# A change to a kernel

A Trainium2 kernel in Tile for eight cores. Each change is traced through the code before it is run; then its result is given, and at the end why.

## The inputs

From the reference program:

~~~python
D_MODEL = 1024
BATCH = 1
SEQ = 512
DEPTH = 2
D_FF = 2816
LRU_WIDTH = 1024
LRU_HEADS = 4
LRU_HEAD_DIM = LRU_WIDTH // LRU_HEADS
LRU_CONV = 4
LRU_PAD = (2, 1)
LRU_C = 8.0
SC_WIDTH = 512
SC_CONV = 3
SC_PAD = (1, 1)
SGU_WIDTH = 512
SGU_HEADS = 4
SGU_HEAD_DIM = SGU_WIDTH // SGU_HEADS
CHUNK = 128
N_BRANCH = 3
EPS = 1e-6
_PART = (LRU_WIDTH, LRU_WIDTH, SC_WIDTH, SC_WIDTH, SC_WIDTH,
         SGU_WIDTH, SGU_WIDTH, N_BRANCH * D_MODEL)
D_IN = sum(_PART)
SPLIT_POINTS = tuple(int(p) for p in np.cumsum(_PART)[:-1])
kernel_name = "hybrid_rglru_shortconv_sgu_encoder"
_first_inputs = setup_float32
_narrow_inputs = setup_float32
~~~

The reference program's inputs, by name, type and shape, before any split over the cores:

~~~text
x: bfloat16 [1, 512, 1024]
ffn1_pre_g: bfloat16 [2, 1024]
ffn1_w_gate: bfloat16 [2, 1024, 2816]
ffn1_w_up: bfloat16 [2, 1024, 2816]
ffn1_w_down: bfloat16 [2, 2816, 1024]
ffn1_post_g: bfloat16 [2, 1024]
mix_pre_g: bfloat16 [2, 1024]
w_in: bfloat16 [2, 1024, 7680]
lru_conv_w: bfloat16 [2, 4, 1024]
lru_conv_b: bfloat16 [2, 1024]
lru_wa: bfloat16 [2, 2, 4, 256, 256]
lru_ba: bfloat16 [2, 2, 1024]
lru_wx: bfloat16 [2, 2, 4, 256, 256]
lru_bx: bfloat16 [2, 2, 1024]
lru_lambda: bfloat16 [2, 2, 1024]
lru_w_out: bfloat16 [2, 1024, 1024]
sc_conv_w: bfloat16 [2, 3, 512]
sc_w_out: bfloat16 [2, 512, 1024]
sgu_ln_g: bfloat16 [2, 512]
sgu_ln_b: bfloat16 [2, 512]
sgu_w_s: bfloat16 [2, 4, 128, 128]
sgu_b: bfloat16 [2, 4, 128]
sgu_w_out: bfloat16 [2, 512, 1024]
w_o: bfloat16 [2, 1024, 1024]
mix_post_g: bfloat16 [2, 1024]
ffn2_pre_g: bfloat16 [2, 1024]
ffn2_w_gate: bfloat16 [2, 1024, 2816]
ffn2_w_up: bfloat16 [2, 1024, 2816]
ffn2_w_down: bfloat16 [2, 2816, 1024]
ffn2_post_g: bfloat16 [2, 1024]
~~~

## The kernel

This version passes the check below.

~~~python
from concourse import mybir
import concourse.bass as bass
from concourse.masks import make_identity
FP = mybir.dt.float32
BF = mybir.dt.bfloat16
I32 = mybir.dt.int32
A = mybir.AluOpType
AF = mybir.ActivationFunctionType
AX = mybir.AxisListType.X
CORES = ("core_a", "core_b", "hbm")
GROUPS = [list(range(8))]
L, D, F, S = 2, 1024, 2816, 512
FS = F // 8
NCH, CH = 4, 128
T = CH // 8
EPS = 1e-6
def input_shard_spec():
    return {
        "ffn1_w_gate": (None, None, CORES),
        "ffn1_w_up": (None, None, CORES),
        "ffn1_w_down": (None, CORES, None),
        "ffn2_w_gate": (None, None, CORES),
        "ffn2_w_up": (None, None, CORES),
        "ffn2_w_down": (None, CORES, None),
        "lru_wa": (None, None, ("core_a", "core_b"), None, "hbm"),
        "lru_wx": (None, None, ("core_a", "core_b"), None, "hbm"),
        "lru_ba": (None, None, CORES),
        "lru_bx": (None, None, CORES),
        "lru_lambda": (None, None, CORES),
        "lru_w_out": (None, None, CORES),
        "sc_conv_w": (None, None, CORES),
        "sc_w_out": (None, None, CORES),
        "sgu_ln_g": (None, CORES),
        "sgu_ln_b": (None, CORES),
        "sgu_w_s": (None, ("core_a", "core_b"), None, None),
        "sgu_b": (None, ("core_a", "core_b"), None),
        "sgu_w_out": (None, None, CORES),
        "w_o": (None, CORES, None),
    }
def kernel(tc, ins, outs):
    nc = tc.nc
    V, SC, PE, GP, SY = nc.vector, nc.scalar, nc.tensor, nc.gpsimd, nc.sync
    pid = SY.partition_id()
    out = outs[0]
    with (
        tc.sbuf_pool(name="const", bufs=1) as cst,
        tc.sbuf_pool(name="wts", bufs=2) as wp,
        tc.sbuf_pool(name="act", bufs=1) as ap,
        tc.sbuf_pool(name="tmp", bufs=2) as tp,
        tc.psum_pool(name="ps", bufs=7) as ps,
        tc.psum_pool(name="pss", bufs=1) as pss,
    ):
        def bank(dt=FP, n=512):
            return ps.tile([128, n], dt, name="bank", tag="bank")
        x_in = []
        for c in range(NCH):
            t = ap.tile([128, D], BF, name=f"xin{c}", tag=f"recv{c}")
            SY.dma_start(out=t[:], in_=ins["x"][0, c * CH:(c + 1) * CH, :])
            x_in.append(t)
        xown = ap.tile([NCH * T, D], BF, name="xown", tag="xc")
        for c in range(NCH):
            SY.dma_start(out=xown[c * T:(c + 1) * T, :], in_=ins["x"][0, bass.ds(pid * T + c * CH, T), :])
        ident = cst.tile([128, 128], BF, name="ident")
        make_identity(nc, ident[:])
        ones = cst.tile([128, 128], BF, name="ones")
        V.memset(ones[:], 1.0 / D)
        one_row = cst.tile([1, 128], BF, name="one_row")
        V.memset(one_row[:], 1.0)
        gains = {}
        for n, mul in (("ffn1_pre_g", 1.0), ("ffn1_post_g", 0.5), ("mix_pre_g", 1.0), ("mix_post_g", 1.0),
                       ("ffn2_pre_g", 1.0), ("ffn2_post_g", 0.5)):
            raw = cst.tile([128, L, 8], BF, name=n + "_b")
            SC.dma_start(out=raw[:], in_=ins[n][:, :].rearrange("l (p k) -> p l k", p=128))
            if mul != 1.0:
                g = cst.tile([128, L, 8], FP, name=n)
                V.tensor_scalar(out=g[:], in0=raw[:], scalar1=mul, scalar2=None, op0=A.mult)
                raw = g
            gains[n] = raw
        def ffn_weights(l, which):
            wg = wp.tile([128, 8, 384], BF, name="wg", tag="wg")
            wu = wp.tile([128, 8, 384], BF, name="wu", tag="wu")
            wd = wp.tile([128, 3, D], BF, name="wd", tag="wd")
            for w, n in ((wg, "gate"), (wu, "up")):
                GP.memset(w[:, :, FS:384], 0.0)
                src = ins[f"{which}_w_{n}"][l].rearrange("(p k) f -> p k f", p=128)
                for h in range(2):
                    SY.dma_start(out=w[:, 4 * h:4 * h + 4, 0:FS], in_=src[:, 4 * h:4 * h + 4, :])
            GP.memset(wd[96:128, 2, :], 0.0)
            src = ins[f"{which}_w_down"][l]
            SY.dma_start(out=wd[:, 0:2, :], in_=src[0:256, :].rearrange("(j p) d -> p j d", p=128))
            SY.dma_start(out=wd[0:96, 2, :], in_=src[256:352, :])
            return wg, wu, wd
        OWN, OTH = pid * 128, (pid // 2) * 256 + (1 - pid % 2) * 128
        small = {}
        def load_small():
            with nc.allow_non_contiguous_dma(reason="small per-channel parameters"):
                t = cst.tile([128, L, 4, 2], BF, name="convw")
                for l in range(L):
                    for j, off in ((0, OWN), (1, OTH)):
                        SY.dma_start(out=t[:, l, :, j], in_=ins["lru_conv_w"][l][:, bass.ds(off, 128)].rearrange("k c -> c k"))
                small["convw"] = t
                t = cst.tile([128, L, 2], BF, name="convb")
                for j, off in ((0, OWN), (1, OTH)):
                    SY.dma_start(out=t[:, :, j], in_=ins["lru_conv_b"][:, bass.ds(off, 128)].rearrange("l c -> c l"))
                small["convb"] = t
                for n in ("lru_ba", "lru_bx", "lru_lambda"):
                    t = cst.tile([128, L, 2], BF, name=n)
                    SC.dma_start(out=t[:], in_=ins[n][:, :, :].rearrange("l r c -> c l r"))
                    small[n] = t
                t = cst.tile([128, L, 3], BF, name="scw")
                V.memset(t[:], 0.0)
                SC.dma_start(out=t[0:64], in_=ins["sc_conv_w"][:, :, :].rearrange("l k c -> c l k"))
                small["scw"] = t
            for n in ("sgu_ln_g", "sgu_ln_b"):
                t = cst.tile([128, L, 64], BF, name=n)
                SC.dma_start(out=t[:], in_=ins[n][:, :].partition_broadcast(128))
                small[n] = t
            t = cst.tile([128, L, 128], BF, name="wsr")
            SC.dma_start(out=t[:], in_=ins["sgu_w_s"][:, 0].rearrange("l p q -> p l q"))
            wst = cst.tile([128, L, 128], BF, name="wst")
            for l in range(L):
                pt = bank(BF, 128)
                PE.transpose(pt[:], t[:, l, :], ident[:])
                V.tensor_copy(out=wst[:, l, :], in_=pt[:])
            small["wst"] = wst
            t = cst.tile([1, L, 128], BF, name="sgub")
            SC.dma_start(out=t[:], in_=ins["sgu_b"][:, :, :].rearrange("l o p -> o l p"))
            small["sgub"] = t
            hb = cst.tile([128, 2, L, 2], FP, name="hb")
            V.tensor_scalar(out=hb[:, 0], in0=small["lru_ba"][:], scalar1=0.5, scalar2=None, op0=A.mult)
            V.tensor_scalar(out=hb[:, 1], in0=small["lru_bx"][:], scalar1=0.5, scalar2=None, op0=A.mult)
            small["hb"] = hb
            hc = cst.tile([128, 2, L, 2], FP, name="hc")
            sp = cst.tile([128, L, 2], FP, name="sp")
            SC.activation(sp[:], small["lru_lambda"][:], AF.Softplus, scale=-1.0)
            V.tensor_scalar(out=hc[:, 0], in0=sp[:], scalar1=4.0, scalar2=None, op0=A.mult)
            V.tensor_scalar(out=hc[:, 1], in0=sp[:], scalar1=-4.0, scalar2=None, op0=A.mult)
            small["hc"] = hc
            cb = cst.tile([128, L, 2], FP, name="cb")
            V.tensor_copy(out=cb[:], in_=small["convb"][:])
            small["cb"] = cb
            for l in range(L):
                dg = cst.tile([128, 2, 4, 128], BF, name=f"diag{l}")
                for j in range(2):
                    for k in range(4):
                        V.tensor_scalar(out=dg[:, j, k, :], in0=ident[:], scalar1=small["convw"][:, l, k, j:j + 1],
                                        scalar2=None, op0=A.mult)
                small[f"diag{l}"] = dg
                ds = cst.tile([128, 3, 128], BF, name=f"sdiag{l}")
                for k in range(3):
                    V.tensor_scalar(out=ds[:, k, :], in0=ident[:], scalar1=small["scw"][:, l, k:k + 1],
                                    scalar2=None, op0=A.mult)
                small[f"sdiag{l}"] = ds
        def mix_weights(l):
            src = ins["w_in"][l].rearrange("(p k) c -> p k c", p=128)
            w = {}
            def cols(name, parts):
                t = wp.tile([128, 8, 128], BF, name=name, tag=name)
                o = 0
                for off, n in parts:
                    SY.dma_start(out=t[:, :, o:o + n], in_=src[:, :, bass.ds(off, n)])
                    o += n
                w[name] = t
            cols("wx0", [(OWN + 1024, 128)])
            cols("wx1", [(OTH + 1024, 128)])
            cols("wP", [(pid * 64 + 2048, 64), (pid * 64 + 3584, 64)])
            cols("wQ", [(pid * 64 + 2560, 64), (pid * 64 + 4096, 64)])
            cols("wR", [(pid * 64 + 3072, 128)])
            cols("wG", [(OWN, 128)])
            t = wp.tile([128, 2, 2, 2, 128], BF, name="wrx", tag="wrx")
            for i, n in enumerate(("lru_wa", "lru_wx")):
                for r in range(2):
                    for kk, off in ((0, (pid % 2) * 128), (1, (1 - pid % 2) * 128)):
                        SY.dma_start(out=t[:, i, r, kk, :], in_=ins[n][l, r, 0][bass.ds(off, 128), :])
            w["wrx"] = t
            for b in range(3):
                cols(f"wm{b}", [(OWN + 4608 + b * 1024, 128)])
            t = wp.tile([128, 8, 128], BF, name="wla", tag="wla")
            SY.dma_start(out=t[:], in_=ins["lru_w_out"][l].rearrange("(r p) d -> p r d", p=128))
            w["wla"] = t
            t = wp.tile([128, 8, 128], BF, name="wbc", tag="wbc")
            SY.dma_start(out=t[0:64], in_=ins["sc_w_out"][l].rearrange("(r p) d -> p r d", p=64))
            SY.dma_start(out=t[64:128], in_=ins["sgu_w_out"][l].rearrange("(r p) d -> p r d", p=64))
            w["wbc"] = t
            t = wp.tile([128, D], BF, name="wo", tag="wo")
            SY.dma_start(out=t[:], in_=ins["w_o"][l])
            w["wo"] = t
            return w
        def rsqrt(x, n, tag):
            y = tp.tile([128, n], FP, name="rs_y", tag=f"rs_y{tag}")
            t = tp.tile([128, n], FP, name="rs_t", tag=f"rs_t{tag}")
            V.tensor_scalar(out=y[:].bitcast(I32), in0=x.bitcast(I32), scalar1=-0.5, scalar2=1597463007.0,
                            op0=A.mult, op1=A.add)
            for _ in range(2):
                V.scalar_tensor_tensor(out=t[:], in0=y[:], scalar=-0.5, in1=y[:], op0=A.mult, op1=A.mult)
                V.tensor_tensor(out=t[:], in0=t[:], in1=x, op=A.mult)
                V.scalar_tensor_tensor(out=y[:], in0=t[:], scalar=1.5, in1=y[:], op0=A.add, op1=A.mult)
            return y
        def bcast_tok(g):
            return g.unsqueeze(2).to_broadcast([128, 8, T])
        def exchange(kind, dst, src, stream, **kw):
            with tc.collective(replica_groups=GROUPS, shared_outs=[dst], sems=1, stream=stream) as cc:
                (recv,) = cc.sems
                n = cc.remote_dma_broadcast_einops(dst, src, remote_sem=recv, **kw)
                cc.wait_inc(recv, n, acquire=[dst])
        def mean_sq(v, tag):
            sq = tp.tile([128, 8, T], BF, name="sq", tag="sq" + tag)
            SC.activation(sq[:], v, AF.Square)
            ms = pss.tile([128, T], FP, name="ms", tag="ms")
            for k in range(8):
                PE.matmul(ms[:], lhsT=ones[:], rhs=sq[:, k, :], start=k == 0, stop=k == 7)
            xs = tp.tile([128, T], FP, name="msx", tag="msx" + tag)
            V.tensor_scalar(out=xs[:], in0=ms[:], scalar1=EPS, scalar2=None, op0=A.add)
            return rsqrt(xs[:], T, tag)
        xT = [None] * NCH
        def spread(c, acc, scale):
            send = ap.tile([128, 8, 8, T], BF, name=f"send{c}", tag=f"send{c}")
            recv = ap.tile([128, 8, 8 * T], BF, name=f"recv{c}", tag=f"recv{c}")
            for h in range(2):
                dst = send[:, :, 4 * h:4 * h + 4, :].rearrange("p s k t -> p k s t")
                srcp = acc[h][:].rearrange("p (k s t) -> p k s t", k=4, s=8)
                if h == 0:
                    SC.activation(dst, srcp, AF.Identity, scale=scale)
                else:
                    V.tensor_scalar(out=dst, in0=srcp, scalar1=scale, scalar2=None, op0=A.mult)
            exchange("a2a", recv[:], send[:].rearrange("p s k t -> p s (k t)"), f"c{c}", rearrange="R p S f -> S p R f")
            f = tp.tile([128, 8, T], FP, name="fsum", tag="fsum")
            V.tensor_reduce(out=f[:].rearrange("p k t -> p (k t)"), in_=recv[:].rearrange("p r f -> p f r"), op=A.add, axis=AX)
            return f
        def residual(c, f, gpost, gnext):
            rs = mean_sq(f[:], "a")
            sg = tp.tile([128, 8, T], FP, name="sg", tag="sg")
            V.tensor_tensor(out=sg[:], in0=f[:], in1=bcast_tok(gpost), op=A.mult)
            V.tensor_tensor(out=sg[:], in0=sg[:], in1=rs[:].unsqueeze(1).to_broadcast([128, 8, T]), op=A.mult)
            xn = ap.tile([128, 8, T], FP, name=f"xT{c}", tag=f"xT{c}", bufs=2)
            V.tensor_tensor(out=xn[:], in0=sg[:], in1=xT[c], op=A.add)
            xT[c] = xn[:]
            mine = ap.tile([128, 8, T], BF, name=f"mine{c}", tag=f"mine{c}")
            if gnext is None:
                V.tensor_copy(out=mine[:], in_=xn[:])
                pt = bank(BF, 1024)
                for k in range(8):
                    PE.transpose(pt[0:T, k * 128:(k + 1) * 128], mine[:, k, :], ident[:])
                row = ap.tile([T, D], BF, name=f"row{c}", tag=f"send{c}")
                SC.copy(row[:].rearrange("t (m k) -> t k m", k=8), pt[0:T, :].rearrange("t (k m) -> t k m", k=8))
                fin = ap.tile([T, 8, D], BF, name=f"fin{c}", tag="big", bufs=2)
                exchange("ag", fin[:], row[:], f"c{c}", repeat="R p f -> S p R f")
                SY.dma_start(out=out[0, c * CH:(c + 1) * CH, :].rearrange("(r t) d -> t r d", r=8), in_=fin[:])
                return None
            rs = mean_sq(xn[:], "b")
            xg = tp.tile([128, 8, T], FP, name="xg", tag="xg")
            V.tensor_tensor(out=xg[:], in0=xn[:], in1=bcast_tok(gnext), op=A.mult)
            V.tensor_tensor(out=mine[:], in0=xg[:], in1=rs[:].unsqueeze(1).to_broadcast([128, 8, T]), op=A.mult)
            every = ap.tile([128, 8, 8, T], BF, name=f"every{c}", tag=f"every{c}")
            exchange("ag", every[:].rearrange("p r k t -> p r (k t)"), mine[:].rearrange("p k t -> p (k t)"), f"c{c}",
                     repeat="R p f -> S p R f")
            return every
        def ffn(xn, w):
            wg, wu, wd = w
            pg, pu = bank(), bank()
            for p, wt in ((pg, wg), (pu, wu)):
                for j in range(3):
                    for k in range(8):
                        PE.matmul(p[:, j * CH:(j + 1) * CH], lhsT=wt[:, k, j * 128:(j + 1) * 128], rhs=xn[:, :, k, :],
                                  start=k == 0, stop=k == 7)
            sg = tp.tile([128, 3 * CH], BF, name="silu", tag="silu")
            SC.activation(sg[:], pg[:, 0:3 * CH], AF.Silu)
            h = tp.tile([128, 3, CH], BF, name="hT", tag="hT")
            V.tensor_tensor(out=h[:].rearrange("p j t -> p (j t)"), in0=pu[:, 0:3 * CH], in1=sg[:], op=A.mult)
            acc = (bank(), bank())
            for dt in range(8):
                for j in range(3):
                    PE.matmul(acc[dt // 4][:, (dt % 4) * CH:(dt % 4 + 1) * CH],
                              lhsT=wd[:, j, :].rearrange("p (m k) -> p k m", k=8)[:, dt, :], rhs=h[:, j, :],
                              start=j == 0, stop=j == 2)
            return acc
        def mixer(l, xn, w):
            xl = ap.tile([128, 2, S + 3], BF, name="xl", tag="xl")
            GP.memset(xl[:, :, 0:2], 0.0)
            GP.memset(xl[:, :, S + 2:S + 3], 0.0)
            gg = ap.tile([128, S], BF, name="gg", tag="gg")
            Pt = ap.tile([128, S], BF, name="Pt", tag="Pt")
            Qt = ap.tile([128, S], BF, name="Qt", tag="Qt")
            cx = ap.tile([128, S + 2], BF, name="cx", tag="cx")
            GP.memset(cx[:], 0.0)
            th = ap.tile([128, 3, S], BF, name="th", tag="th")
            vt = ap.tile([128, NCH, 64], FP, name="vt", tag="vt")
            st = ap.tile([128, NCH, 2], FP, name="st", tag="st")
            for c in range(NCH):
                s0, s1 = c * CH, (c + 1) * CH
                def proj(p, j, wn):
                    for k in range(8):
                        PE.matmul(p[:, j * CH:(j + 1) * CH], lhsT=w[wn][:, k, :], rhs=xn[c][:, :, k, :],
                                  start=k == 0, stop=k == 7)
                px = bank()
                proj(px, 0, "wx0")
                proj(px, 1, "wx1")
                V.tensor_copy(out=xl[:, :, 2 + s0:2 + s1], in_=px[:, 0:2 * CH].rearrange("p (j t) -> p j t", j=2))
                pg = bank()
                for j, n in enumerate(("wQ", "wP", "wR", "wG")):
                    proj(pg, j, n)
                SC.activation(Qt[64:128, s0:s1], pg[64:128, 0:CH], AF.Gelu_apprx_tanh)
                SC.activation(Pt[64:128, s0:s1], pg[64:128, CH:2 * CH], AF.Gelu_apprx_tanh)
                SC.activation(gg[:, s0:s1], pg[:, 3 * CH:4 * CH], AF.Gelu_apprx_tanh)
                V.tensor_copy(out=Qt[0:64, s0:s1], in_=pg[0:64, 0:CH])
                V.tensor_copy(out=Pt[0:64, s0:s1], in_=pg[0:64, CH:2 * CH])
                V.tensor_tensor(out=cx[0:64, 1 + s0:1 + s1], in0=pg[0:64, 2 * CH:3 * CH], in1=Qt[0:64, s0:s1], op=A.mult)
                pv = bank(BF, 128)
                PE.transpose(pv[:], Qt[:, s0:s1], ident[:])
                SC.activation(vt[:, c, :], pv[:, 64:128], AF.Identity, accum_out=st[:, c, 0:1])
                junk = tp.tile([128, 64], FP, name="junk", tag="junk")
                SC.activation(junk[:], vt[:, c, :], AF.Square, accum_out=st[:, c, 1:2])
                pm = bank()
                for b in range(3):
                    proj(pm, b, f"wm{b}")
                SC.activation(th[:, :, s0:s1], pm[:, 0:3 * CH].rearrange("p (b t) -> p b t", b=3), AF.Tanh, scale=0.5)
            stg = ap.tile([128, 8, NCH * 2], FP, name="stg", tag="stg")
            exchange("ag", stg[:], st[:].rearrange("p c s -> p (c s)"), "st", repeat="R p f -> S p R f")
            sm = tp.tile([128, NCH, 2], FP, name="sm", tag="sm")
            V.tensor_reduce(out=sm[:].rearrange("p c s -> p (c s)"), in_=stg[:].rearrange("p r f -> p f r"), op=A.add, axis=AX)
            V.tensor_scalar(out=sm[:], in0=sm[:], scalar1=1.0 / 512, scalar2=None, op0=A.mult)
            var = tp.tile([128, NCH], FP, name="var", tag="var")
            V.scalar_tensor_tensor(out=var[:], in0=sm[:, :, 0], scalar=-1.0, in1=sm[:, :, 0], op0=A.mult, op1=A.mult)
            V.tensor_tensor(out=var[:], in0=var[:], in1=sm[:, :, 1], op=A.add)
            V.tensor_scalar(out=var[:], in0=var[:], scalar1=0.0, scalar2=EPS, op0=A.max, op1=A.add)
            rs = rsqrt(var[:], NCH, "v")
            for c in range(NCH):
                V.tensor_scalar(out=vt[:, c, :], in0=vt[:, c, :], scalar1=sm[:, c, 0:1], scalar2=rs[:, c:c + 1],
                                op0=A.subtract, op1=A.mult)
            V.tensor_tensor(out=vt[:], in0=vt[:], in1=small["sgu_ln_g"][:, l].unsqueeze(1).to_broadcast([128, NCH, 64]), op=A.mult)
            vn = ap.tile([128, NCH, 128], BF, name="vn", tag="vn")
            GP.memset(vn[:, :, 0:64], 0.0)
            V.tensor_tensor(out=vn[:, :, 64:128], in0=vt[:], in1=small["sgu_ln_b"][:, l].unsqueeze(1).to_broadcast([128, NCH, 64]), op=A.add)
            pbc = ap.tile([128, S], BF, name="pbc", tag="pbc")
            pmx = bank()
            for c in range(NCH):
                PE.matmul(pmx[:, c * CH:(c + 1) * CH], lhsT=vn[:, c, :], rhs=small["wst"][:, l, :], start=True, stop=False)
                PE.matmul(pmx[:, c * CH:(c + 1) * CH], lhsT=one_row[:], rhs=small["sgub"][:, l, :], start=False, stop=True)
            V.tensor_tensor(out=pbc[64:128, :], in0=pmx[64:128, :], in1=Pt[64:128, :], op=A.mult)
            psc = bank()
            for k in range(3):
                PE.matmul(psc[:], lhsT=small[f"sdiag{l}"][:, k, :], rhs=cx[:, k:k + S], start=k == 0, stop=k == 2)
            V.tensor_tensor(out=pbc[0:64, :], in0=psc[0:64, :], in1=Pt[0:64, :], op=A.mult)
            pbcg = ap.tile([128, 8, S], BF, name="pbcg", tag="big", bufs=2)
            exchange("ag", pbcg[:], pbc[:], "bc", repeat="R p f -> S p R f")
            xc = ap.tile([128, 2, S], BF, name="xc", tag="xc")
            for j in range(2):
                pc = bank()
                for k in range(4):
                    PE.matmul(pc[:], lhsT=small[f"diag{l}"][:, j, k, :], rhs=xl[:, j, k:k + S], start=k == 0, stop=k == 3)
                SC.activation(xc[:, j, :], pc[:], AF.Identity, bias=small["cb"][:, l, j:j + 1])
            hs = []
            for r in range(2):
                zs = []
                for i in range(2):
                    pz = bank()
                    for kk in range(2):
                        PE.matmul(pz[:], lhsT=w["wrx"][:, i, r, kk, :], rhs=xc[:, kk, :], start=kk == 0, stop=kk == 1)
                    zt = tp.tile([128, S], FP, name="zt", tag=f"zt{i}")
                    SC.activation(zt[:], pz[:], AF.Tanh, scale=0.5, bias=small["hb"][:, i, l, r:r + 1])
                    zs.append(zt)
                ta, ti = zs
                at = tp.tile([128, S], FP, name="at", tag="at")
                SC.activation(at[:], ta[:], AF.Exp, scale=small["hc"][:, 1, l, r:r + 1], bias=small["hc"][:, 1, l, r:r + 1])
                tt = tp.tile([128, S], FP, name="tt", tag="tt")
                SC.activation(tt[:], ta[:], AF.Tanh, scale=small["hc"][:, 0, l, r:r + 1], bias=small["hc"][:, 0, l, r:r + 1])
                a2 = tp.tile([128, S], FP, name="a2", tag="a2")
                V.tensor_tensor(out=a2[:], in0=at[:], in1=at[:], op=A.mult)
                V.scalar_tensor_tensor(out=a2[:], in0=a2[:], scalar=1.0, in1=tt[:], op0=A.add, op1=A.mult)
                SC.activation(tt[:], a2[:], AF.Sqrt, scale=0.25)
                V.scalar_tensor_tensor(out=ti[:], in0=ti[:], scalar=1.0, in1=xc[:, 0, :], op0=A.add, op1=A.mult)
                V.tensor_tensor(out=ti[:], in0=ti[:], in1=tt[:], op=A.mult)
                h = tp.tile([128, S], FP, name="h", tag="h")
                o = slice(None) if r == 0 else slice(None, None, -1)
                V.tensor_tensor_scan(h[:, o], at[:, o], ti[:, o], 0.0, A.mult, A.add)
                hs.append(h)
            V.tensor_tensor(out=hs[0][:], in0=hs[0][:], in1=hs[1][:], op=A.add)
            pa = ap.tile([128, S], BF, name="pa", tag="pa")
            V.tensor_tensor(out=pa[:], in0=hs[0][:], in1=gg[:], op=A.mult)
            pag = ap.tile([128, 8, S], BF, name="pag", tag="big", bufs=2)
            exchange("ag", pag[:], pa[:], "a", repeat="R p f -> S p R f")
            yb, yc, ya = bank(), bank(), bank()
            for k in range(8):
                PE.matmul(yb[:], lhsT=w["wbc"][0:64, k, :], rhs=pbcg[0:64, k, :], start=k == 0, stop=k == 7)
            for k in range(8):
                PE.matmul(yc[:], lhsT=w["wbc"][64:128, k, :], rhs=pbcg[64:128, k, :], start=k == 0, stop=k == 7)
            for k in range(8):
                PE.matmul(ya[:], lhsT=w["wla"][:, k, :], rhs=pag[:, k, :], start=k == 0, stop=k == 7)
            mb = tp.tile([128, S], FP, name="mb", tag="zt0")
            mc = tp.tile([128, S], FP, name="mc", tag="zt1")
            V.scalar_tensor_tensor(out=mb[:], in0=th[:, 1, :], scalar=1.0, in1=yb[:], op0=A.add, op1=A.mult)
            V.scalar_tensor_tensor(out=mc[:], in0=th[:, 2, :], scalar=1.0, in1=yc[:], op0=A.add, op1=A.mult)
            V.tensor_tensor(out=mb[:], in0=mb[:], in1=mc[:], op=A.add)
            mm = ap.tile([128, S], BF, name="mm", tag="mm")
            ma = tp.tile([128, S], FP, name="ma", tag="a2")
            V.scalar_tensor_tensor(out=ma[:], in0=th[:, 0, :], scalar=1.0, in1=ya[:], op0=A.add, op1=A.mult)
            V.tensor_tensor(out=mm[:], in0=ma[:], in1=mb[:], op=A.add)
            res = []
            for c in range(NCH):
                acc = (bank(), bank())
                for dt in range(8):
                    PE.matmul(acc[dt // 4][:, (dt % 4) * CH:(dt % 4 + 1) * CH],
                              lhsT=w["wo"][:].rearrange("p (m k) -> p k m", k=8)[:, dt, :],
                              rhs=mm[:, c * CH:(c + 1) * CH], start=True, stop=True)
                res.append(spread(c, acc, 0.5))
            return res
        wf = ffn_weights(0, "ffn1")
        xn = []
        pT = bank(BF, 1024)
        for k in range(8):
            PE.transpose(pT[:, k * 64:(k + 1) * 64], xown[:].rearrange("t (m k) -> t k m", k=8)[:, k, :], ident[0:64, 0:64])
        for c in range(NCH):
            t = ap.tile([128, 8, T], FP, name=f"xT{c}", tag=f"xT{c}", bufs=2)
            V.tensor_copy(out=t[:], in_=pT[:, 0:512].rearrange("p (k c t) -> p k c t", k=8, c=NCH)[:, :, c, :])
            xT[c] = t[:]
        ss = cst.tile([128, NCH], FP, name="ss")
        for c in range(NCH):
            junk = tp.tile([128, D], BF, name="junkx", tag="at")
            SC.activation(junk[:], x_in[c][:], AF.Square, accum_out=ss[:, c:c + 1])
            V.tensor_scalar(out=ss[:, c:c + 1], in0=ss[:, c:c + 1], scalar1=1.0 / D, scalar2=EPS, op0=A.mult, op1=A.add)
            rs = rsqrt(ss[:, c:c + 1], 1, "x")
            xs = tp.tile([128, D], BF, name="xs", tag="tt")
            V.tensor_scalar(out=xs[:], in0=x_in[c][:], scalar1=rs[:], scalar2=None, op0=A.mult)
            pt = bank(BF, 1024)
            for k in range(8):
                PE.transpose(pt[:, k * 128:(k + 1) * 128], xs[:].rearrange("t (m k) -> t k m", k=8)[:, k, :], ident[:])
            every = ap.tile([128, 8, 8, T], BF, name=f"every{c}", tag=f"every{c}")
            for k in range(8):
                V.tensor_scalar(out=every[:, :, k, :], in0=pt[:, k * 128:(k + 1) * 128].rearrange("p (r t) -> p r t", r=8),
                                scalar1=gains["ffn1_pre_g"][:, 0, k:k + 1], scalar2=None, op0=A.mult)
            xn.append(every)
        for l in range(L):
            if l == 0:
                wm = mix_weights(0)
                load_small()
            nxt = []
            for c in range(NCH):
                f = spread(c, ffn(xn[c], wf), 1.0)
                nxt.append(residual(c, f, gains["ffn1_post_g"][:, l, :], gains["mix_pre_g"][:, l, :]))
            xn = nxt
            wf = ffn_weights(l, "ffn2")
            fs = mixer(l, xn, wm)
            xn = [residual(c, fs[c], gains["mix_post_g"][:, l, :], gains["ffn2_pre_g"][:, l, :]) for c in range(NCH)]
            if l + 1 < L:
                wm = mix_weights(l + 1)
                wf2 = ffn_weights(l + 1, "ffn1")
            nxt = []
            for c in range(NCH):
                f = spread(c, ffn(xn[c], wf), 1.0)
                nxt.append(residual(c, f, gains["ffn2_post_g"][:, l, :], gains["ffn1_pre_g"][:, l + 1, :] if l + 1 < L else None))
            xn = nxt
            if l + 1 < L:
                wf = wf2
~~~

## The check

Each version is built for the chip and then run in the instruction-level simulator with its race detector on. The run must end, and the outputs must be finite and agree with the reference within bounds. A version can fail by a data race, a semaphore race, a deadlock, NaN or inf, wrong values, a read of memory that it has not written, or a refusal by the build. The simulator fills memory that was never written with NaN and refuses most reads of bytes that still belong to an earlier tile. Tile gives a tile its slot at its first write; tiles of one tag take their slots in the order in which the code first writes them, while other ready work may be reordered; a deadlock over slots is found when the kernel is built. The race detector takes semaphore waits and drains, with what follows from them, as order. Queue order serves between TensorE's matmuls and transposes, except in the row-tile case below; on another engine it does not order a compute instruction's write after an earlier compute instruction's read, whatever the distance. It also counts as data races, when nothing orders them, two engines on one PSUM bank and 32-partition quadrant, reads included; two matmuls from different row tiles of one tiling mode into one bank and quadrant; and two Pool instructions in which different Q7 cores both read or both write the same 16 partitions, the cores being counted from each operand's start partition. A wait on an engine's compute instruction covers its earlier compute instructions. Most reads of SBUF or PSUM bytes last written under another tensor's name are refused, padding included.

## Change 1, to the kernel above

~~~diff
--- before.py
+++ after.py
@@ -14,6 +14,7 @@
 NCH, CH = 4, 128
 T = CH // 8
 EPS = 1e-6
+PACE = 2200
 def input_shard_spec():
     return {
         "ffn1_w_gate": (None, None, CORES),
@@ -52,14 +53,39 @@
     ):
         def bank(dt=FP, n=512):
             return ps.tile([128, n], dt, name="bank", tag="bank")
+        pending = []
+        meter = [0]
+        def load(*args, **kw):
+            pending.append((args, kw))
+        def release(after=None):
+            args, kw = pending.pop(0)
+            d = SY.dma_start(*args, **kw)
+            if after is not None:
+                tc.add_manual_dep(d.ins, after.ins.name, mybir.DependencyInfo(mybir.DependencyClass.Sync, mybir.DependencyReason.DATA),
+                                  reason="weight loads keep pace with the matmuls")
+        def flush():
+            while pending:
+                release()
+        def pace(inst, columns):
+            meter[0] += columns
+            while meter[0] >= PACE:
+                meter[0] -= PACE
+                if pending:
+                    release(inst)
+        def group(dst, pairs):
+            n = len(pairs)
+            for i, (lhsT, rhs) in enumerate(pairs):
+                inst = PE.matmul(dst, lhsT=lhsT, rhs=rhs, start=i == 0, stop=i == n - 1)
+            cols = 1
+            for d in dst.shape[1:]:
+                cols *= d
+            pace(inst, cols * n)
         x_in = []
         for c in range(NCH):
             t = ap.tile([128, D], BF, name=f"xin{c}", tag=f"recv{c}")
-            SY.dma_start(out=t[:], in_=ins["x"][0, c * CH:(c + 1) * CH, :])
             x_in.append(t)
-        xown = ap.tile([NCH * T, D], BF, name="xown", tag="xc")
-        for c in range(NCH):
-            SY.dma_start(out=xown[c * T:(c + 1) * T, :], in_=ins["x"][0, bass.ds(pid * T + c * CH, T), :])
+        def load_x(c):
+            load(out=x_in[c][:], in_=ins["x"][0, c * CH:(c + 1) * CH, :])
         ident = cst.tile([128, 128], BF, name="ident")
         make_identity(nc, ident[:])
         ones = cst.tile([128, 128], BF, name="ones")
@@ -76,6 +102,11 @@
                 V.tensor_scalar(out=g[:], in0=raw[:], scalar1=mul, scalar2=None, op0=A.mult)
                 raw = g
             gains[n] = raw
+            if n == "ffn1_pre_g":
+                gain_f = {}
+                g = cst.tile([128, L, 8], FP, name=n + "_f")
+                V.tensor_copy(out=g[:], in_=raw[:])
+                gain_f[n] = g
         def ffn_weights(l, which):
             wg = wp.tile([128, 8, 384], BF, name="wg", tag="wg")
             wu = wp.tile([128, 8, 384], BF, name="wu", tag="wu")
@@ -84,11 +115,12 @@
                 GP.memset(w[:, :, FS:384], 0.0)
                 src = ins[f"{which}_w_{n}"][l].rearrange("(p k) f -> p k f", p=128)
                 for h in range(2):
-                    SY.dma_start(out=w[:, 4 * h:4 * h + 4, 0:FS], in_=src[:, 4 * h:4 * h + 4, :])
+                    load(out=w[:, 4 * h:4 * h + 4, 0:FS], in_=src[:, 4 * h:4 * h + 4, :])
             GP.memset(wd[96:128, 2, :], 0.0)
             src = ins[f"{which}_w_down"][l]
-            SY.dma_start(out=wd[:, 0:2, :], in_=src[0:256, :].rearrange("(j p) d -> p j d", p=128))
-            SY.dma_start(out=wd[0:96, 2, :], in_=src[256:352, :])
+            for j in range(2):
+                load(out=wd[:, j, :], in_=src[j * 128:(j + 1) * 128, :])
+            load(out=wd[0:96, 2, :], in_=src[256:352, :])
             return wg, wu, wd
         OWN, OTH = pid * 128, (pid // 2) * 256 + (1 - pid % 2) * 128
         small = {}
@@ -158,7 +190,8 @@
                 t = wp.tile([128, 8, 128], BF, name=name, tag=name)
                 o = 0
                 for off, n in parts:
-                    SY.dma_start(out=t[:, :, o:o + n], in_=src[:, :, bass.ds(off, n)])
+                    for k in range(0, 8, 512 // n):
+                        load(out=t[:, k:k + 512 // n, o:o + n], in_=src[:, k:k + 512 // n, bass.ds(off, n)])
                     o += n
                 w[name] = t
             cols("wx0", [(OWN + 1024, 128)])
@@ -171,19 +204,20 @@
             for i, n in enumerate(("lru_wa", "lru_wx")):
                 for r in range(2):
                     for kk, off in ((0, (pid % 2) * 128), (1, (1 - pid % 2) * 128)):
-                        SY.dma_start(out=t[:, i, r, kk, :], in_=ins[n][l, r, 0][bass.ds(off, 128), :])
+                        load(out=t[:, i, r, kk, :], in_=ins[n][l, r, 0][bass.ds(off, 128), :])
             w["wrx"] = t
             for b in range(3):
                 cols(f"wm{b}", [(OWN + 4608 + b * 1024, 128)])
             t = wp.tile([128, 8, 128], BF, name="wla", tag="wla")
-            SY.dma_start(out=t[:], in_=ins["lru_w_out"][l].rearrange("(r p) d -> p r d", p=128))
+            for h in range(2):
+                load(out=t[:, 4 * h:4 * h + 4, :], in_=ins["lru_w_out"][l][h * 512:(h + 1) * 512].rearrange("(r p) d -> p r d", p=128))
             w["wla"] = t
             t = wp.tile([128, 8, 128], BF, name="wbc", tag="wbc")
-            SY.dma_start(out=t[0:64], in_=ins["sc_w_out"][l].rearrange("(r p) d -> p r d", p=64))
-            SY.dma_start(out=t[64:128], in_=ins["sgu_w_out"][l].rearrange("(r p) d -> p r d", p=64))
+            load(out=t[0:64], in_=ins["sc_w_out"][l].rearrange("(r p) d -> p r d", p=64))
+            load(out=t[64:128], in_=ins["sgu_w_out"][l].rearrange("(r p) d -> p r d", p=64))
             w["wbc"] = t
             t = wp.tile([128, D], BF, name="wo", tag="wo")
-            SY.dma_start(out=t[:], in_=ins["w_o"][l])
+            load(out=t[:], in_=ins["w_o"][l])
             w["wo"] = t
             return w
         def rsqrt(x, n, tag):
@@ -260,19 +294,15 @@
             pg, pu = bank(), bank()
             for p, wt in ((pg, wg), (pu, wu)):
                 for j in range(3):
-                    for k in range(8):
-                        PE.matmul(p[:, j * CH:(j + 1) * CH], lhsT=wt[:, k, j * 128:(j + 1) * 128], rhs=xn[:, :, k, :],
-                                  start=k == 0, stop=k == 7)
+                    group(p[:, j * CH:(j + 1) * CH], [(wt[:, k, j * 128:(j + 1) * 128], xn[:, :, k, :]) for k in range(8)])
             sg = tp.tile([128, 3 * CH], BF, name="silu", tag="silu")
             SC.activation(sg[:], pg[:, 0:3 * CH], AF.Silu)
             h = tp.tile([128, 3, CH], BF, name="hT", tag="hT")
             V.tensor_tensor(out=h[:].rearrange("p j t -> p (j t)"), in0=pu[:, 0:3 * CH], in1=sg[:], op=A.mult)
             acc = (bank(), bank())
             for dt in range(8):
-                for j in range(3):
-                    PE.matmul(acc[dt // 4][:, (dt % 4) * CH:(dt % 4 + 1) * CH],
-                              lhsT=wd[:, j, :].rearrange("p (m k) -> p k m", k=8)[:, dt, :], rhs=h[:, j, :],
-                              start=j == 0, stop=j == 2)
+                group(acc[dt // 4][:, (dt % 4) * CH:(dt % 4 + 1) * CH],
+                      [(wd[:, j, :].rearrange("p (m k) -> p k m", k=8)[:, dt, :], h[:, j, :]) for j in range(3)])
             return acc
         def mixer(l, xn, w):
             xl = ap.tile([128, 2, S + 3], BF, name="xl", tag="xl")
@@ -289,9 +319,7 @@
             for c in range(NCH):
                 s0, s1 = c * CH, (c + 1) * CH
                 def proj(p, j, wn):
-                    for k in range(8):
-                        PE.matmul(p[:, j * CH:(j + 1) * CH], lhsT=w[wn][:, k, :], rhs=xn[c][:, :, k, :],
-                                  start=k == 0, stop=k == 7)
+                    group(p[:, j * CH:(j + 1) * CH], [(w[wn][:, k, :], xn[c][:, :, k, :]) for k in range(8)])
                 px = bank()
                 proj(px, 0, "wx0")
                 proj(px, 1, "wx1")
@@ -346,33 +374,37 @@
             xc = ap.tile([128, 2, S], BF, name="xc", tag="xc")
             for j in range(2):
                 pc = bank()
-                for k in range(4):
-                    PE.matmul(pc[:], lhsT=small[f"diag{l}"][:, j, k, :], rhs=xl[:, j, k:k + S], start=k == 0, stop=k == 3)
+                group(pc[:], [(small[f"diag{l}"][:, j, k, :], xl[:, j, k:k + S]) for k in range(4)])
                 SC.activation(xc[:, j, :], pc[:], AF.Identity, bias=small["cb"][:, l, j:j + 1])
-            hs = []
+            zt = {}
+            for i in range(2):
+                for r in range(2):
+                    pz = bank()
+                    group(pz[:], [(w["wrx"][:, i, r, kk, :], xc[:, kk, :]) for kk in range(2)])
+                    t = tp.tile([128, S], FP, name="zt", tag=f"zt{i}")
+                    SC.activation(t[:], pz[:], AF.Tanh, scale=0.5, bias=small["hb"][:, i, l, r:r + 1])
+                    zt[i, r] = t
+            at, tt, a2, hs = [], [], [], []
             for r in range(2):
-                zs = []
-                for i in range(2):
-                    pz = bank()
-                    for kk in range(2):
-                        PE.matmul(pz[:], lhsT=w["wrx"][:, i, r, kk, :], rhs=xc[:, kk, :], start=kk == 0, stop=kk == 1)
-                    zt = tp.tile([128, S], FP, name="zt", tag=f"zt{i}")
-                    SC.activation(zt[:], pz[:], AF.Tanh, scale=0.5, bias=small["hb"][:, i, l, r:r + 1])
-                    zs.append(zt)
-                ta, ti = zs
-                at = tp.tile([128, S], FP, name="at", tag="at")
-                SC.activation(at[:], ta[:], AF.Exp, scale=small["hc"][:, 1, l, r:r + 1], bias=small["hc"][:, 1, l, r:r + 1])
-                tt = tp.tile([128, S], FP, name="tt", tag="tt")
-                SC.activation(tt[:], ta[:], AF.Tanh, scale=small["hc"][:, 0, l, r:r + 1], bias=small["hc"][:, 0, l, r:r + 1])
-                a2 = tp.tile([128, S], FP, name="a2", tag="a2")
-                V.tensor_tensor(out=a2[:], in0=at[:], in1=at[:], op=A.mult)
-                V.scalar_tensor_tensor(out=a2[:], in0=a2[:], scalar=1.0, in1=tt[:], op0=A.add, op1=A.mult)
-                SC.activation(tt[:], a2[:], AF.Sqrt, scale=0.25)
+                t = tp.tile([128, S], FP, name="at", tag="at")
+                SC.activation(t[:], zt[0, r][:], AF.Exp, scale=small["hc"][:, 1, l, r:r + 1], bias=small["hc"][:, 1, l, r:r + 1])
+                at.append(t)
+                t = tp.tile([128, S], FP, name="tt", tag="tt")
+                SC.activation(t[:], zt[0, r][:], AF.Tanh, scale=small["hc"][:, 0, l, r:r + 1], bias=small["hc"][:, 0, l, r:r + 1])
+                tt.append(t)
+            for r in range(2):
+                t = tp.tile([128, S], FP, name="a2", tag="a2")
+                V.tensor_tensor(out=t[:], in0=at[r][:], in1=at[r][:], op=A.mult)
+                V.scalar_tensor_tensor(out=t[:], in0=t[:], scalar=1.0, in1=tt[r][:], op0=A.add, op1=A.mult)
+                a2.append(t)
+            for r in range(2):
+                SC.activation(tt[r][:], a2[r][:], AF.Sqrt, scale=0.25)
+                ti = zt[1, r]
                 V.scalar_tensor_tensor(out=ti[:], in0=ti[:], scalar=1.0, in1=xc[:, 0, :], op0=A.add, op1=A.mult)
-                V.tensor_tensor(out=ti[:], in0=ti[:], in1=tt[:], op=A.mult)
+                V.tensor_tensor(out=ti[:], in0=ti[:], in1=tt[r][:], op=A.mult)
                 h = tp.tile([128, S], FP, name="h", tag="h")
                 o = slice(None) if r == 0 else slice(None, None, -1)
-                V.tensor_tensor_scan(h[:, o], at[:, o], ti[:, o], 0.0, A.mult, A.add)
+                V.tensor_tensor_scan(h[:, o], at[r][:, o], ti[:, o], 0.0, A.mult, A.add)
                 hs.append(h)
             V.tensor_tensor(out=hs[0][:], in0=hs[0][:], in1=hs[1][:], op=A.add)
             pa = ap.tile([128, S], BF, name="pa", tag="pa")
@@ -380,12 +412,9 @@
             pag = ap.tile([128, 8, S], BF, name="pag", tag="big", bufs=2)
             exchange("ag", pag[:], pa[:], "a", repeat="R p f -> S p R f")
             yb, yc, ya = bank(), bank(), bank()
-            for k in range(8):
-                PE.matmul(yb[:], lhsT=w["wbc"][0:64, k, :], rhs=pbcg[0:64, k, :], start=k == 0, stop=k == 7)
-            for k in range(8):
-                PE.matmul(yc[:], lhsT=w["wbc"][64:128, k, :], rhs=pbcg[64:128, k, :], start=k == 0, stop=k == 7)
-            for k in range(8):
-                PE.matmul(ya[:], lhsT=w["wla"][:, k, :], rhs=pag[:, k, :], start=k == 0, stop=k == 7)
+            group(yb[:], [(w["wbc"][0:64, k, :], pbcg[0:64, k, :]) for k in range(8)])
+            group(yc[:], [(w["wbc"][64:128, k, :], pbcg[64:128, k, :]) for k in range(8)])
+            group(ya[:], [(w["wla"][:, k, :], pag[:, k, :]) for k in range(8)])
             mb = tp.tile([128, S], FP, name="mb", tag="zt0")
             mc = tp.tile([128, S], FP, name="mc", tag="zt1")
             V.scalar_tensor_tensor(out=mb[:], in0=th[:, 1, :], scalar=1.0, in1=yb[:], op0=A.add, op1=A.mult)
@@ -399,20 +428,16 @@
             for c in range(NCH):
                 acc = (bank(), bank())
                 for dt in range(8):
-                    PE.matmul(acc[dt // 4][:, (dt % 4) * CH:(dt % 4 + 1) * CH],
-                              lhsT=w["wo"][:].rearrange("p (m k) -> p k m", k=8)[:, dt, :],
-                              rhs=mm[:, c * CH:(c + 1) * CH], start=True, stop=True)
+                    group(acc[dt // 4][:, (dt % 4) * CH:(dt % 4 + 1) * CH],
+                          [(w["wo"][:].rearrange("p (m k) -> p k m", k=8)[:, dt, :], mm[:, c * CH:(c + 1) * CH])])
                 res.append(spread(c, acc, 0.5))
             return res
+        load_x(0)
         wf = ffn_weights(0, "ffn1")
+        for c in range(1, NCH):
+            pending.insert(2 + 2 * c, ((), dict(out=x_in[c][:], in_=ins["x"][0, c * CH:(c + 1) * CH, :])))
+        flush()
         xn = []
-        pT = bank(BF, 1024)
-        for k in range(8):
-            PE.transpose(pT[:, k * 64:(k + 1) * 64], xown[:].rearrange("t (m k) -> t k m", k=8)[:, k, :], ident[0:64, 0:64])
-        for c in range(NCH):
-            t = ap.tile([128, 8, T], FP, name=f"xT{c}", tag=f"xT{c}", bufs=2)
-            V.tensor_copy(out=t[:], in_=pT[:, 0:512].rearrange("p (k c t) -> p k c t", k=8, c=NCH)[:, :, c, :])
-            xT[c] = t[:]
         ss = cst.tile([128, NCH], FP, name="ss")
         for c in range(NCH):
             junk = tp.tile([128, D], BF, name="junkx", tag="at")
@@ -426,18 +451,37 @@
                 PE.transpose(pt[:, k * 128:(k + 1) * 128], xs[:].rearrange("t (m k) -> t k m", k=8)[:, k, :], ident[:])
             every = ap.tile([128, 8, 8, T], BF, name=f"every{c}", tag=f"every{c}")
             for k in range(8):
-                V.tensor_scalar(out=every[:, :, k, :], in0=pt[:, k * 128:(k + 1) * 128].rearrange("p (r t) -> p r t", r=8),
-                                scalar1=gains["ffn1_pre_g"][:, 0, k:k + 1], scalar2=None, op0=A.mult)
+                src, dst = pt[:, k * 128:(k + 1) * 128].rearrange("p (r t) -> p r t", r=8), every[:, :, k, :]
+                g = gain_f["ffn1_pre_g"][:, 0, k:k + 1]
+                if k % 2:
+                    V.tensor_scalar(out=dst, in0=src, scalar1=g, scalar2=None, op0=A.mult)
+                else:
+                    SC.activation(dst, src, AF.Identity, scale=g)
             xn.append(every)
+        def own_tokens():
+            xown = ap.tile([NCH * T, D], BF, name="xown", tag="xc")
+            for c in range(NCH):
+                SY.dma_start(out=xown[c * T:(c + 1) * T, :], in_=ins["x"][0, bass.ds(pid * T + c * CH, T), :])
+            pT = bank(BF, 1024)
+            for k in range(8):
+                PE.transpose(pT[:, k * 64:(k + 1) * 64], xown[:].rearrange("t (m k) -> t k m", k=8)[:, k, :], ident[0:64, 0:64])
+            for c in range(NCH):
+                t = ap.tile([128, 8, T], FP, name=f"xT{c}", tag=f"xT{c}", bufs=2)
+                V.tensor_copy(out=t[:], in_=pT[:, 0:512].rearrange("p (k c t) -> p k c t", k=8, c=NCH)[:, :, c, :])
+                xT[c] = t[:]
         for l in range(L):
             if l == 0:
                 wm = mix_weights(0)
-                load_small()
             nxt = []
             for c in range(NCH):
-                f = spread(c, ffn(xn[c], wf), 1.0)
+                acc = ffn(xn[c], wf)
+                if l == 0 and c == 0:
+                    own_tokens()
+                f = spread(c, acc, 1.0)
                 nxt.append(residual(c, f, gains["ffn1_post_g"][:, l, :], gains["mix_pre_g"][:, l, :]))
             xn = nxt
+            if l == 0:
+                load_small()
             wf = ffn_weights(l, "ffn2")
             fs = mixer(l, xn, wm)
             xn = [residual(c, fs[c], gains["mix_post_g"][:, l, :], gains["ffn2_pre_g"][:, l, :]) for c in range(NCH)]
~~~

### Trace

1. Hunks in order.
   - `PACE = 2200`: a new constant.
   - `pending`, `meter`, `load`, `release`, `flush`, `pace`, `group`: loads are queued on a Python list and emitted one at a time as matmul columns accumulate. `x_in` loads are queued and the early `xown` is removed.
   - `gain_f`: an fp32 copy of `ffn1_pre_g`, [128, 2, 8], in `cst`.
   - `ffn_weights`: loads go through `load`; the `wd` load is split per `j`. Tags `wg`, `wu`, `wd`.
   - `mix_weights`: all loads go through `load` and are split smaller. Tags `wx0` to `wo`.
   - `ffn`, `proj`, conv, `yb`/`yc`/`ya` and output matmuls go through `group`. Banks unchanged.
   - Gate section: reordered by function; tags `zt0`, `zt1`, `at`, `tt`, `a2`, `h`.
   - Prologue: `load_x(0)`, `pending.insert`, `flush()`; `every` is written by alternating engines.
   - `own_tokens` after the first `ffn`; `load_small` moved after the first FFN.

2. Prologue queue. After `load_x(0)` and `ffn_weights(0, "ffn1")` the list is x0, wg, wg, wu, wu, wd, wd, wd: 8 entries. `pending.insert(2 + 2 * c, ...)` at c = 1, 2, 3 inserts at 4, 6 and 8, giving 11 entries. `flush()` emits all of them with no manual dependency. Every read of `x_in[c]`, `wg`, `wu` and `wd` for the first FFN follows in the code, so these are written first. Closed by `while pending: release()`.

3. `gain_f` and the split evacuation. `g` is written by `V.tensor_copy(out=g[:], in_=raw[:])` in the loop, before `gain_f["ffn1_pre_g"]` is read. `SC.activation(dst, src, AF.Identity, scale=g)` reads bf16 from PSUM and writes bf16 to SBUF; the Trainium skill's PSUM page permits ScalarE reads of any dtype at element alignment, and the ScalarE page permits a [128,1] pointer scale. ScalarE and VectorE now read one bank `pt`, which the PSUM page names a collision if simultaneous. Tile serializes a same-bank pair of different engines within a tensor, so the accesses are ordered.

4. `own_tokens`. `xown` takes tag `xc`, first written before any mixer `xc`. The bank pool has 7 slots; at this call two `acc` banks are live and `pT` adds one. `xT[c]` for all four c is set before the first `residual` reads it. Order of first writes in `xT{c}` stays initial tile, then `xn`. Closed.

5. Gate section slots. `zt` is written four times, two per tag, with `bufs=2`: `zt[0,0]`, `zt[0,1]` in `zt0`; `zt[1,0]`, `zt[1,1]` in `zt1`. All are live together and fit. `at`, `tt`, `a2`, `h` each have two live tiles in two slots. The later `mb`, `mc`, `ma` reuse `zt0`, `zt1`, `a2` after the scans have consumed them. The four `pz` banks fit in 7, each freed by its tanh. No slot cycle appears.

6. Do the queued mixer weights come out before they are read? First the queue length. `cols` with n = 128 makes 512 // 128 = 4 rows of k per load, so 2 loads; with n = 64, 1 load per part.
   - wx0 2, wx1 2, wP 2, wQ 2, wR 2, wG 2: entries 1 to 12.
   - wrx 2 × 2 × 2 = 8: entries 13 to 20.
   - wm0 2, wm1 2, wm2 2: entries 21 to 26.
   - wla 2, wbc 2, wo 1: entries 27 to 31.
   `mix_weights(0)` is called after `flush()`, so all 31 wait for `pace`.

7. Columns in the first FFN. Each gate/up group writes [128, 128], so `cols` = 128 and it counts 128 × 8 = 1024; six groups give 6144. Each down group counts 128 × 3 = 384; eight give 3072. One `ffn` call counts 9216.
   - After c = 0: 9216 = 4 × 2200 + 416, 4 releases.
   - After c = 1: 18432 = 8 × 2200 + 832, 8 releases.
   - After c = 3: 36864 = 16 × 2200 + 1664, 16 releases.
   Nothing in `spread`, `residual` or `mean_sq` calls `pace`: `mean_sq` uses `PE.matmul` directly, and the transposes are uncounted.

8. Between the FFN and the mixer stand `load_small()`, which emits its DMAs directly, and `wf = ffn_weights(l, "ffn2")`, which appends 4 + 2 + 1 = 7 more entries at the tail. Neither releases anything, and no `flush()` is there. At mixer entry 16 entries are emitted: wx0, wx1, wP, wQ, wR, wG whole, and four of the eight `wrx` loads. `meter[0]` is 1664.

9. Mixer, c = 0, each `proj` counting 1024 after its matmuls are emitted:
   - wx0: 2688, release entry 17, meter 488.
   - wx1: 1512, none.
   - wQ: 2536, release 18, meter 336.
   - wP: 1360, none.
   - wR: 2384, release 19, meter 184.
   - wG: 1208, none.
   - wm0: its eight matmuls are emitted now, with 19 entries released.
   Entry 20 is the last of `wrx`; `wm0` is entries 21 and 22. Thus `PE.matmul(dst, lhsT=lhsT, ...)` reads `w["wm0"][:, k, :]` when no instruction in the code has yet written that tile. Only afterwards does `pace(inst, cols * n)` reach 2232 and release entry 20.

10. Does anything else write `wm0`? The tile comes from `t = wp.tile([128, 8, 128], BF, name=name, tag=name)`, with no memset and no other DMA. The next groups read `wm1` (meter 32 to 1056) and `wm2` (to 2080), neither written either, both without a release. So all three gate projections of chunk 0 in layer 0 precede their loads.

11. Can the scheduler repair this? Dependencies are taken from the order of accesses as traced; a read traced before the write becomes a write-after-read, so the later load is kept behind the matmul. The `release(inst)` edge concerns the matmul that triggered the release and does not move a load ahead of an earlier reader. In the earlier version the `SY.dma_start` calls stood in `mix_weights` itself, before any reader; the queue takes that away.

12. Remaining places. `wrx` gets entry 20 in chunk 0, well before its read. The manual dependency orders a DMA after an already emitted matmul, if its arguments take the documented meaning. Later weights need no count, since the first chunk already fails.

13. Weighing. The evacuation by two engines, the slot order and the prologue close. The `wm0` read is deterministic: 19 releases against the 22 needed, on every schedule. A tile read with no earlier write has no valid contents, and since Tile gives the slot at the first write, the reader may not even own bytes. The forecast is a read of memory never written; a slot deadlock or a refusal by the build is the less likely form of the same fault.

Verdict before the run: it reads memory that it has not written, or goes out of bounds (chance of passing: 3 in 100).

### Result

The version read memory that it had not written, or went out of bounds.

~~~text
concourse.bass_interp.WorkerFailure: Worker process crashed during simulation: 1 (exit code 1), 3 (exit code 1), 4 (exit code 1), 5 (exit code 1), 6 (exit code 1), 7 (exit code 1), 8 (exit code 1)
Worker 1 raised RuntimeError: Attempt to read data for sbuf tensor wm0_298 (id: 53) accessed memory that's uninitialized
(The other workers' errors are in this exception's `raised`, and on stderr.)
~~~

## Trying a fix

Steps 8 to 10 found it: Worker 1's `wm0_298` is `wm0` read after 19 of 22 needed releases. The same slip awaits layer 1's `ffn1`: its seven loads queue behind 31, with 17 releases. Queueing them first and flushing before the mixer supplies writes ahead of reads.

~~~diff
--- before.py
+++ after.py
@@ -483,10 +483,11 @@
             if l == 0:
                 load_small()
+            flush()
             wf = ffn_weights(l, "ffn2")
             fs = mixer(l, xn, wm)
             xn = [residual(c, fs[c], gains["mix_post_g"][:, l, :], gains["ffn2_pre_g"][:, l, :]) for c in range(NCH)]
             if l + 1 < L:
+                wf2 = ffn_weights(l + 1, "ffn1")
                 wm = mix_weights(l + 1)
-                wf2 = ffn_weights(l + 1, "ffn1")
             nxt = []
             for c in range(NCH):
~~~

The flush emits 15 loads before mixer 0. Mixer 0 then makes 28 releases, enough for the seven `ffn2` loads. The next FFN makes 17, covering the seven `ffn1` loads and ten mixer loads; layer 1's first FFN makes 17 more, and the flush emits the last four. No tile or slot is added. A fault in the gate section or the manual dependencies, which the first failure hid, is the remaining risk, judged small. Chance of passing: 87 in 100.

The patched version passed the check.

The run confirms that the writes now precede their readers; which edit did what was not tested, and the patched version was not run on a chip. By the counts the flush cures the reported read of `wm0`, and queueing the `ffn1` loads first cures the same slip in layer 1, which the flush alone would leave. Given up is the pacing of 15 layer 0 loads and the last four of layer 1. Releasing up to each tile's last load before its first group would free fewer early and would not rest on `PACE`.

## Why change 1 failed

The deciding rule is the code's own order: a DMA exists only once `release` pops its entry, and `pace` counts columns with no regard to the tile that the next group reads. Before the change, `SY.dma_start` in `mix_weights` and `ffn_weights` came before every reader. A chip would be harmed: the matmul would multiply by whatever those SBUF bytes held.

The trace in hindsight. Step 9 decided it, on the counts of steps 6 to 8, and those counts hold when recounted. Two side remarks are loose or wrong: step 1 has all mixer loads "split smaller", yet the `wrx`, `wbc`, `wo` and 64-column loads stay unsplit, as step 6 counts them; and step 5 has the scans consume `zt0` and `a2`, whose last readers are the activations. Neither bears on the fault.

Step 12 stopped at the first chunk with "Later weights need no count", so layer 1's first FFN went unexamined. The patched version avoids that case by queueing the `ffn1` loads ahead of the mixer's. The remark in step 13 that "the reader may not even own bytes" was a guess. The result settles its doubt between forms: the kernel built, and the simulator refused the read.

To carry over. Where a change defers loads into a queue drained by a work counter, count for each reader how many entries have been released before it is emitted, and compare with the position of the last load that writes bytes it reads.
